# A change to a kernel

A Trainium2 kernel in raw Bass. Each change is traced through the code before it is run; then its result is given, and at the end why.

## The inputs

From the reference program:

~~~python
D_MODEL = 1024
BATCH = 1
SEQ = 512
DEPTH = 2
N_EVEN = (DEPTH + 1) // 2
N_ODD = DEPTH // 2
GDN_HEAD_DIM = 128
GDN_WIDTH = D_MODEL // 2
GDN_HEADS = GDN_WIDTH // GDN_HEAD_DIM
CONV_K = 4
CHUNK = 64
S5_WIDTH = D_MODEL - GDN_WIDTH
S5_GROUP = 16
S5_GROUPS = S5_WIDTH // S5_GROUP
S5_STATE = 64
SB_HEAD_DIM = 128
SB_HEADS = D_MODEL // SB_HEAD_DIM
QBLOCK = 128
FFN_HIDDEN = -(-8 * D_MODEL // (3 * 256)) * 256
EVEN_IN = 4 * GDN_WIDTH + 2 * GDN_HEADS + S5_WIDTH
NORM_EPS = 1e-6
kernel_name = "hybrid_gdn_s5_stickbreak_adaln"
~~~

The reference program's inputs, by name, type and shape:

~~~text
x: float32 [1, 512, 1024]
c: float32 [1, 1024]
ada_w: float32 [2, 1024, 6144]
ada_b: float32 [2, 6144]
norm_mix_w: float32 [2, 1024]
norm_ffn_w: float32 [2, 1024]
ffn_w_in: float32 [2, 1024, 5632]
ffn_w_out: float32 [2, 2816, 1024]
hy_w_in: float32 [1, 1024, 2568]
hy_conv_w: float32 [1, 4, 1536]
hy_a_log: float32 [1, 4]
hy_dt_bias: float32 [1, 4]
hy_head_norm_w: float32 [1, 128]
s5_lam_re: float32 [1, 32, 64]
s5_lam_im: float32 [1, 32, 64]
s5_log_dt: float32 [1, 32]
s5_b_re: float32 [1, 32, 64, 16]
s5_b_im: float32 [1, 32, 64, 16]
s5_c_re: float32 [1, 32, 16, 64]
s5_c_im: float32 [1, 32, 16, 64]
s5_d: float32 [1, 512]
s5_glu_w: float32 [1, 512, 512]
s5_glu_b: float32 [1, 512]
hy_w_out: float32 [1, 1024, 1024]
sb_w_in: float32 [1, 1024, 3072]
sb_w_out: float32 [1, 1024, 1024]
final_norm_w: float32 [1024]
~~~

## The kernel

This version passes the check below. Parts that the changes do not touch are left out, as marked.

~~~python
from contextlib import ExitStack
import numpy as np
import concourse.bass as bass
from concourse import mybir
F32 = mybir.dt.float32
F32R = mybir.dt.float32r
I32 = mybir.dt.int32
ALU = mybir.AluOpType
ACT = mybir.ActivationFunctionType
AX = mybir.AxisListType
P = 128
T = 512
D = 1024
KT = D // P
TT = T // P
F = 2816
W = 512
NH = 4
# ... lines 19 to 26 left out
B_U, B_QKV, B_Z, B_GLU, B_OUT0, B_FF0 = 0, 4, 16, 20, 24, 32
# ... lines 28 to 50 left out
def trunk(nc, x, c, ada_w, ada_b, norm_mix_w, norm_ffn_w, ffn_w_in, ffn_w_out, hy_w_in, hy_conv_w,
# ... lines 52 to 55 left out
    with ctx:
        base = -(-nc.sbuf_base // 64) * 64
        def at(name, offset, shape, dt=F32):
            return nc.alloc_sbuf_tensor_at(name, shape, dt, offset=base + round(offset * KB))
# ... lines 60 to 73 left out
        ada_first = [at(f"ada_first{g}", o, [P, 4, D]) for g, o in enumerate((48, 96, 138, 80))]
# ... lines 75 to 98 left out
        ys_hi, ys_lo = at("ys_hi", 154, [P, 4, T], F32R), at("ys_lo", 182, [P, 4, T], F32R)
        ada0_in = [at(f"ada0_in{s}", 178 + 4 * s, [P, 1024]) for s in range(2)]
        ada0_acc = [at("ada0_acc0", 186, [P, 1024]), at("ada0_acc1", 194.5, [P, 1024])]
        conv = at("conv", 96, [P, 3, NH, T])
        z_act = at("z_act", 170, [P, NH, T])
# ... lines 104 to 111 left out
        o_n, o_z = gdn("o_n", 120), at("o_z", 128, [P, NH, T])
        mo_hi, mo_lo = at("mo_hi", 72, [P, NH, T], F32R), at("mo_lo", 80, [P, NH, T], F32R)
        sb_qk = at("sb_qk", 144, [P, 2, 4, T])
# ... lines 115 to 120 stand in the diff
        ident_r, below_r = at("ident_r", 118, [P, P], F32R), at("below_r", 118.5, [P, P], F32R)
        out_tok = at("out_tok", 64, [P, TT, D])
        cursor = [190.0]
# ... lines 124 to 127 left out
        ident, ones, triu, tril, below = (small(n, [P, P])
                                          for n in ("ident", "ones", "triu", "tril", "below"))
        bd_lower = small("bd_lower", [P, P])
        level = [small(f"level{i}", [P, P]) for i in range(3)]
        tmp = [small(f"tmp{i}", [P, T]) for i in range(2)]
        S = at("S", 194.5, [P, NH, P])
        sq = small("sq", [P, T])
        skip = at("skip", 194.5, [GH, G, GH])
        sq_sum = small("sq_sum", [P, T])
        diag = small("diag", [P, TT, P])
        vec_a, vec_b = at("vec_a", 174.0, [96, P]), at("vec_b", 174.5, [93, P])
        ba_row = at("ba_row", 136, [8, T])
# ... lines 140 to 142 left out
        c_col, c_act = small("c_col", [P, 8]), small("c_act", [P, 8])
# ... lines 144 to 146 left out
        ba = small("ba", [P, TT, 8])
        beta, g_log, gc, gc_exp, k_fac, s_fac = (small(n, [P, TT, NH]) for n in (
            "beta", "g_log", "gc", "gc_exp", "k_fac", "s_fac"))
        g_t = [at(f"g_t{i}", 177.5 + 0.0625 * i, [P, TT, NH]) for i in range(2)]
# ... lines 151 to 154 left out
        bd_upper = small("bd_upper", [P, P])
        lam = at("lam", 184, [P, 12, PAIRS])
        q_pw = at("q_pw", 200.5, [P, 2, SC, PAIRS])
# ... lines 158 to 163 stand in the diff
        TAP_BANKS, W_BANKS = (1, 7, 4, 5), (5, 7, 4)
        CONV, NMIX, NFFN, NFIN, GLUB, HNW = 0, 48, 64, 80, 88, 92
        banks = ctx.enter_context(nc.psum_tensor("banks", [P, 8, T], F32))
        bank = [banks[:, i, :] for i in range(8)]
# ... lines 168 to 174 left out
        block_done, block_free = sem("block_done"), sem("block_free")
        x_in, vec_in, c_in, lam_in, bc_in, gdn_in = (sem(n) for n in (
# ... lines 177 to 179 left out
        vec_t, vec_ready, c_ready = sem("vectors_turned"), sem("vectors_ready"), sem("c_ready")
# ... lines 181 to 183 left out
        first_ld = [sem(f"ada_first{g}_loaded") for g in range(8)]
# ... lines 185 to 187 left out
        sq_zero, shift_sum = sem("square_sums_zeroed"), sem("shift_columns_summed")
        ada_used, mod_sum, mod_done = sem("ada_tiles_used"), sem("mod_summed"), sem("mod_ready")
        sq_done, sq_added, ss_done = sem("squares_ready"), sem("squares_added"), sem("mean_square_ready")
# ... lines 191 to 208 left out
        g_done, gc_sum, gc_diff, gates = (sem(n) for n in (
# ... lines 210 to 232 left out
        g_abs, g_ln, beta_done, o_red, oz_done, glu_hi = (sem(n) for n in (
# ... lines 234 to 260 left out
        def _(sp):
# ... lines 262 to 273 left out
            def ada0_tile(part, t):
                n = 8 * part + t
                if n >= 18:
                    sp.wait_ge(ada_used, n - 1)
                src = ada_w[0].rearrange("(p t) n -> p t n", t=8)[:, t, part * D:(part + 1) * D]
                sp.dma_start(ada0_in[n % 2][:, :], src).then_inc(ada0_ld[n % 2], 16)
# ... lines 280 to 284 left out
            for g in range(8):
                rows = ada_w[0].rearrange("(p t) n -> p t n", t=8)[:, 2 * (g % 4):2 * (g % 4) + 2, :]
                sp.dma_start(ada_first[g // 2][:, 2 * (g % 2):2 * (g % 2) + 2, :],
# ... lines 288 to 296 left out
            for t in range(4):
                sp.wait_ge(block_free, B_U + t + 1)
# ... lines 299 to 308 left out
            for t in range(8):
                ada0_tile(2, t)
                if t % 4 == 3:
# ... lines 312 to 324 stand in the diff
                for t in range(8):
                    ada0_tile(part, t)
            for i in range(SC):
# ... lines 328 to 383 left out
        def _(pe):
# ... lines 385 to 388 left out
            def gemm(b, s, j, rhs_hi, rhs_lo, k_tiles=KT, width=256, units=1, last_tile=None):
# ... lines 390 to 392 left out
                for k in range(k_tiles):
                    if last_tile is not None and k == k_tiles - 1:
                        pe.wait_ge(block_free, last_tile)
# ... lines 396 to 400 left out
            def four_blocks(slot, unit, rhs_hi, rhs_lo, k_tiles=KT, first=False):
                for s in range(2):
                    slot_ready(slot + s)
                    for j in range(2):
                        r = 2 * s + j
                        if not first:
                            pe.wait_ge(block_free, unit + r - 3)
                        gemm(r, s, j, rhs_hi, rhs_lo, k_tiles)
            def as_tiles_come(slot, unit, n, pair, halves_of):
                slot_ready(slot)
                if unit > 0:
                    for two in range(2):
                        pe.wait_ge(block_free, unit + two - 3)
# ... lines 414 to 421 left out
            def norm(n, mods=()):
                def mod_columns(part):
                    for k in range(KT):
                        last = pe.matmul(bank[3][:, 8 * part + k:8 * part + k + 1],
                                         ada1_acc[:, (part % 3) * D + k * P:(part % 3) * D + (k + 1) * P],
                                         ones[:, 0:1], start=True, stop=True)
                    return last
                pe.wait_ge(sq_added, 8 * (n + 1))
                for c_ in range(TT):
                    last = pe.matmul(bank[6][:, c_:c_ + 1], sq_sum[:, c_ * P:(c_ + 1) * P],
                                     ones[:, 0:1], start=True, stop=True)
                last.then_inc(ss_done, 1)
                if mods:
                    pe.wait_ge(ada_used, 64)
                    mod_columns(mods[0])
                pe.wait_ge(diag_done, n + 1)
                pe.matmul(bank[6][:, :], ones[:, :], diag[:, :, :].rearrange("p c i -> p (c i)"),
# ... lines 439 to 443 left out
            def mod_parts(part, accs, n_used, b=7):
                for n, acc in enumerate(accs):
                    pe.wait_ge(ada_used, n_used[n])
                    for k in range(KT):
                        m = 8 * (part + n) + k
                        last = pe.matmul(bank[b][:, m:m + 1], acc[:, k * P:(k + 1) * P], ones[:, 0:1],
                                         start=True, stop=True)
                last.then_inc(mod_sum, 1)
            pe.wait_ge(consts, 1)
            pe.wait_ge(dt_done, 1)
            for n in range(3):
                last = pe.transpose(bank[5][:, 16 * n:16 * n + 16], lam_raw[:, n, :], ident[0:16, 0:16])
            last.then_inc(lam_t, 1)
            def shift_tile(t):
                pe.wait_ge(first_ld[t // 2], 16)
                if t == 0:
                    pe.wait_ge(c_ready, 1)
# ... lines 461 to 470 stand in the diff
                    pe.wait_ge(x_done, k - 3)
                for t in range(TT):
                    last = pe.transpose(bank[k % 4][:, t * P:(t + 1) * P], x_tok[:, t, k * P:(k + 1) * P],
                                        ident[:, :])
                last.then_inc(x_t, 1)
                if k == 3:
                    shift_tile(0)
                    shift_tile(1)
            shift_tile(2)
            shift_tile(3)
            for k in range(KT):
# ... lines 482 to 484 left out
                    pe.wait_ge(xn_done, k - 3)
                for t in range(TT):
# ... lines 487 to 498 stand in the diff
            as_tiles_come(0, B_U, 0, (0, 1), lambda w_: w_[:, :].rearrange("p (k two m) -> p k two m", k=KT, two=2))
            pe.wait_ge(lam_exp, 1)
# ... lines 501 to 509 left out
            for part, b in enumerate((4, 6)):
                for q in range(4):
                    last = pe.transpose(bank[b][:, q * P:(q + 1) * P], c_raw[:, part, q, :], ident[:, :])
            last.then_inc(c_t, 1)
            def ba_turned():
                pe.wait_ge(c_done, 1)
                for t in range(TT):
                    last = pe.transpose(bank[6][:, 300 + 8 * t:308 + 8 * t], ba_row[:, t * P:(t + 1) * P],
                                        ident[0:8, 0:8])
# ... lines 519 to 522 left out
            def w_turned(first, n):
                pe.wait_ge(wt_done, 2)
                pe.wait_ge(ba_copied, 1)
                for q in range(first, first + n):
# ... lines 527 to 531 left out
                    for r in range(4):
                        i = 4 * (q % 4) + r
                        last = pe.transpose(bank[W_BANKS[q % 3]][:, r * P:(r + 1) * P],
                                            src[:, i, :, :].rearrange("p j h -> p (j h)"), ident[:, :])
                    last.then_inc(wt_t_done, 1)
            def blocks_then(slot, unit, then):
                for s in range(2):
                    slot_ready(slot + s)
                    for j in range(2):
                        r = 2 * s + j
                        pe.wait_ge(block_free, unit + r - 3)
                        gemm(r, s, j, hn_hi, hn_lo)
                        if r in then:
                            then[r]()
            blocks_then(2, B_QKV, {0: lambda: w_turned(0, 3), 1: after_second, 2: lambda: w_turned(6, 2)})
            pe.wait_ge(w_done, 8)
            pe.wait_ge(g_abs, 1)
# ... lines 549 to 559 left out
            def squares_summed(w_, heads):
                for hd in heads:
                    pe.wait_ge(qk_sq, NH * w_ + hd + 1)
                    for c_ in range(TT):
                        last = pe.matmul(bank[6 - w_][:, TT * hd + c_:TT * hd + c_ + 1],
                                         tmp_o[hd % 2][:, c_ * P:(c_ + 1) * P], ones[:, 0:1],
                                         start=True, stop=True)
                    last.then_inc(qk_sum, 1)
            def taps():
                pe.wait_ge(bb_done, 1)
                pe.wait_ge(v_done, 1)
                pe.wait_ge(g_abs, 1)
                pe.wait_ge(both_done, 1)
                pe.wait_ge(p_done, 4)
                pe.wait_ge(block_free, B_QKV + 6)
# ... lines 575 to 583 left out
            def gate_sums():
                pe.wait_ge(k_done, 4)
                pe.wait_ge(g_done, 1)
# ... lines 587 to 599 stand in the diff
            def product(name, hd, f, n=TT):
                q, b, _ = gp(name, hd)
                if q >= 4:
# ... lines 603 to 606 left out
            def turn(name, hd, src):
                product(name, hd, lambda o, c_: pe.transpose(o, src[:, hd, c_, :], ident[:, :]))
# ... lines 609 to 656 left out
                pe.wait_ge(x0_done, hd + 1)
                mul("x1", hd, DbT, X)
            for hd in range(NH):
# ... lines 660 to 667 stand in the diff
                mul("x2", hd, DaT, X)
# ... lines 669 to 674 stand in the diff
                mul("x3", hd, DbT, X)
            pe.wait_ge(ys_done, 1)
            pe.wait_ge(mod_done, 3)
# ... lines 678 to 702 left out
            for c_ in range(TT):
                for hd in range(NH):
                    if c_ == 0:
# ... lines 706 to 710 left out
                        pe.wait_ge(block_free, B_OUT0)
# ... lines 712 to 766 left out
            def ffn(layer, slot, unit, n):
                for half, n_f in enumerate(HALVES):
                    def hidden_blocks(i, s):
                        slot_ready(slot + 2 * i + s)
                        for two in range(2):
                            r = 2 * s + two
                            pe.wait_ge(block_free, unit + 4 * i + r - 3)
# ... lines 774 to 794 left out
                    if layer == 1 and half == 1:
                        for m in range(KT):
                            s = m % 4
                            slot_ready(slot + m)
                            pe.wait_ge(block_free, unit + 2 * m - 3)
# ... lines 800 to 804 left out
                    with pe.Fori(0, 2) as i:
                        for s in range(4):
                            slot_ready(slot + 4 * i + s)
                            pe.wait_ge(block_free, unit + 8 * i + 2 * s - 3)
# ... lines 809 to 814 left out
            def project(p_, m):
# ... lines 816 to 819 left out
                pe.wait_ge(block_free, unit - 1)
# ... lines 821 to 837 left out
            def scores(hd):
                if hd % 2 == 0:
                    pe.wait_ge(block_free, B_SB + 3 * hd + 6)
# ... lines 841 to 873 left out
            def first_heads(m):
# ... lines 875 to 877 left out
                pe.wait_ge(block_free, B_OUT1 + m - 1)
# ... lines 879 to 942 left out
            pe.wait_ge(sq_added, 8 * 4 + KT - 1)
            sum_squares(sq_sum, 7).then_inc(ss_done, 1)
            to_tokens(KT - 1)
            pe.wait_ge(sq_done, 8 * 4)
            sum_squares(sq, 6).then_inc(ss_done, 1)
        @block.scalar
        def _(act):
            count = [0]
            def step(ins):
                count[0] += 1
                ins.then_inc(act_step, 1)
                act.wait_ge(act_step, count[0])
# ... lines 955 to 965 left out
            act.dma_start(vec_a[:, :], ada_b.rearrange("l (k p) -> (l k) p", p=P)).then_inc(vec_in, 16)
            act.dma_start(vec_b[NMIX:NMIX + 16, :], norm_mix_w.rearrange("l (k p) -> (l k) p", p=P))\
               .then_inc(vec_in, 16)
            act.dma_start(vec_b[NFFN:NFFN + 16, :], norm_ffn_w.rearrange("l (k p) -> (l k) p", p=P))\
               .then_inc(vec_in, 16)
            act.wait_ge(lam_in, 48)
            act.activation(lam_raw[:, 2, :].rearrange("i (two p) -> i two p", two=2),
                           lam_raw[:, 3, 0:2].unsqueeze(2).to_broadcast([16, 2, GP]), ACT.Exp).then_inc(dt_done, 1)
            act.dma_start(vec_b[NFIN:NFIN + 8, :], final_norm_w.rearrange("(k p) -> k p", p=P))\
               .then_inc(vec_in, 16)
            act.dma_start(vec_b[GLUB:GLUB + 4, :], s5_glu_b[0].rearrange("(k p) -> k p", p=P))\
               .then_inc(vec_in, 16)
            act.dma_start(vec_b[HNW:HNW + 1, :], hy_head_norm_w).then_inc(vec_in, 16)
            act.dma_start(vec_b[CONV:CONV + 48, :], hy_conv_w[0].rearrange("j (b p) -> (j b) p", p=P))\
               .then_inc(vec_in, 16)
            act.wait_ge(c_in, 16)
            act.activation(c_act[:, :], c_col[:, :], ACT.Silu).then_inc(c_ready, 1)
# ... lines 983 to 996 left out
            act.activation(rstd[:, :], ss[:, :], ACT.Sqrt, bias=EPS_C, scale=1.0 / D).then_inc(sd_done, 1)
# ... lines 998 to 1005 left out
            for t in range(TT):
                act.activation(x_tok[:, t, :], x_tok[:, t, :], ACT.Copy, scale=rstd[:, t:t + 1]).then_inc(xn_tok, 1)
# ... lines 1008 to 1014 left out
            def hi(n, s, width=2048, first=False):
                act.wait_ge(raw_in[s], raw_value(n))
                if not first:
                    act.wait_ge(block_done, 2 * (n - 1))
                act.activation(whi[s][:, 0:width], raw[s][:, 0:width], ACT.Copy).then_inc(hi_done, 1)
# ... lines 1020 to 1025 left out
            def norm_hi(n, shift, tiles=range(KT)):
                for k in tiles:
                    act.wait_ge(h_scaled, 8 * n + k + 1)
                    act.activation(hn_hi[:, k, :], tmp[k % 2][:, :], ACT.Identity,
                                   bias=mod[:, shift + k:shift + k + 1]).then_inc(hi_norm, 1)
# ... lines 1031 to 1033 left out
            def square(value, n, m, i=None):
                at_ = m if i is None else m + 4 * i
                act.wait_ge(block_free, value)
                act.wait_ge(sq_added, 8 * n + at_)
                act.activation(sq[:, :], h[:, at_, :], ACT.Square).then_inc(sq_done, 1)
            act.wait_ge(h_scaled, 1)
            for k in range(KT):
                act.activation(hn_hi[:, k, :], x_n[:, k, :], ACT.Identity, bias=mod[:, k:k + 1],
                               scale=n_scale[:, k:k + 1]).then_inc(hi_norm, 1)
# ... lines 1043 to 1046 left out
            act.activation(neg_a[:, :], neg_a[:, :], ACT.Exp).then_inc(neg_a_done, 1)
            for r in range(4):
                act.wait_ge(block_done, B_U + r + 1)
                act.activation(u_perm[:, r, :, :], perm(bank[r]), ACT.Copy).then_inc(block_free, 1)
# ... lines 1051 to 1054 left out
            def squares(n):
# ... lines 1056 to 1059 left out
                act.activation(tmp_o[hd % 2][:, :], conv[:, w_, hd, :], ACT.Square).then_inc(qk_sq, 1)
            def qkv(i):
                def tap(r):
                    act.wait_ge(block_done, B_QKV + 4 * i + r + 1)
                    if i == 0 and r == 0:
                        act.wait_ge(u_out, 64)
                    w3 = vb[:, CONV + 36 + r + 4 * i:CONV + 37 + r + 4 * i]
                    act.activation(conv[:, i, r, :], bank[r], ACT.Identity, scale=w3).then_inc(conv_tap, 1)
                def silu(r):
                    act.wait_ge(block_free, B_QKV + 4 * i + r + 1)
                    act.activation(conv[:, i, r, :], conv[:, i, r, :], ACT.Silu).then_inc(silu_done, 1)
                def squares_of_last(r):
                    if i > 0:
                        squares(4 * (i - 1) + r)
                        squares(4 * (i - 1) + r + 1)
                tap(0)
                if i == 0:
                    w_copied(0, 3)
                tap(1)
                squares_of_last(0)
                silu(0)
                hi_at(4, i, 2, 0)
                if i == 0:
                    w_copied(3, 3)
                tap(2)
                silu(1)
                if i == 0:
                    w_copied(6, 2)
                tap(3)
                squares_of_last(2)
                silu(2)
                hi_at(5, i, 2, 1)
                silu(3)
# ... lines 1093 to 1098 left out
            qkv(0)
            for q in range(4):
                act.wait_ge(p_sum, q + 1)
                dst = (s_re, s_im)[q // 2]
# ... lines 1103 to 1112 stand in the diff
                for par in range(2):
# ... lines 1114 to 1125 stand in the diff
                q, b, _ = gp(name, hd)
                act.wait_ge(gdn_done, q + 1)
                act.activation(dst[:, hd, :, :], bank[b].rearrange("p (c i) -> p c i", c=TT), func)\
                   .then_inc(drained[q % 4], 1)
            def drain_scaled(name, hd, dst, scale):
                q, b, _ = gp(name, hd)
                act.wait_ge(gdn_done, q + 1)
                for c_ in range(TT):
                    last = act.activation(dst[:, hd, c_, :], bank[b][:, c_ * P:(c_ + 1) * P], ACT.Copy,
                                          scale=scale[:, hd, c_:c_ + 1])
                last.then_inc(drained[q % 4], 1)
            for hd in range(NH):
                act.wait_ge(dec_raw, hd + 1)
                act.activation(dec[:, hd, :, :], dec[:, hd, :, :], ACT.Exp).then_inc(dec_exp, 1)
                drain("gr", hd, qdT, ACT.Exp)
# ... lines 1141 to 1143 left out
            for r in range(4):
                act.wait_ge(block_done, B_Z + 4)
                act.activation(z_act[:, r, :], bank[r], ACT.Silu).then_inc(block_free, 1)
            hi(10, 0, 1024)
            hi(11, 1, 1024)
# ... lines 1149 to 1164 left out
            for r in range(4):
# ... lines 1166 to 1168 left out
                act.activation(tmp[r % 2][:, :], bank[r], ACT.Sigmoid,
                               bias=vb[:, GLUB + r:GLUB + r + 1]).then_inc(block_free, 1)
# ... lines 1171 to 1180 left out
            for hd in range(NH):
# ... lines 1182 to 1184 left out
                act.activation(tmp_o[hd % 2][:, :], bank[hd], ACT.Square).then_inc(o_sq_done, 1)
            act.wait_ge(o_eps, 1)
            act.activation(o_rn[:, :, :], o_ss[:, :, :], ACT.Sqrt).then_inc(o_root, 1)
# ... lines 1188 to 1197 left out
            def ffn(layer, slot, unit, n):
                act.preload_act_table(ACT.Silu)
                hidden = FT * layer
                for half, n_f in enumerate(HALVES):
                    with act.Fori(0, n_f // 2) as i:
                        for s in range(2):
                            m = hidden + 2 * i + s
                            act.wait_ge(block_done, unit + 4 * i + 2 * s + 1)
                            act.activation(tmp[0][:, :], bank[2 * s], ACT.Silu).then_inc(gate_act, 1)
# ... lines 1207 to 1235 left out
            def projected(p_, m):
# ... lines 1237 to 1239 left out
                if kind < 2:
                    act.activation(sb_qk[:, kind, n + j, :], bank[b], ACT.Copy,
                                   scale=float(P) ** -0.5 if kind == 0 else 1.0).then_inc(block_free, 1)
                else:
                    act.activation(sb_v[:, 2 * j:2 * j + 2, n:n + 2, :],
                                   bank[7 - j].rearrange("p (t h d) -> p t h d", t=2, h=2), ACT.Copy)\
                       .then_inc(block_free, 1)
# ... lines 1247 to 1250 left out
            def scores(hd):
# ... lines 1252 to 1256 left out
                act.activation(e_b[:, :], e_b[:, :], ACT.Exp).then_inc(sbe, 1)
                act.wait_ge(sbe, hd + 1)
                act.activation(e_b[:, :], e_b[:, :], ACT.Ln, bias=ONE_C).then_inc(sb_spe, 1)
# ... lines 1260 to 1264 left out
            def weights_of(hd):
                act.wait_ge(sb_w, hd + 1)
                act.activation(w_b[:, :], w_b[:, :], ACT.Exp).then_inc(sb_p, 1)
# ... lines 1268 to 1296 left out
            hi(68, 0, 1536)
            softplus_hi(7)
            weights_of(6)
            hi(69, 1, 1536)
            weights_of(7)
# ... lines 1302 to 1317 stand in the diff
            act.activation(rstd[:, :], ss[:, :], ACT.Sqrt, bias=EPS_C, scale=1.0 / D).then_inc(sd_done, 1)
            act.wait_ge(fin_rstd, 1)
            act.activation(out_tok[:, 3, :], out_tok[:, 3, :], ACT.Copy, scale=rstd[:, 3:4]).then_inc(tok_act, 1)
        @block.vector
        def _(dve):
            count = [0]
            def step(ins):
                count[0] += 1
                ins.then_inc(dve_step, 1)
                dve.wait_ge(dve_step, count[0])
            TTO, TS, STT = dve.tensor_tensor, dve.tensor_scalar, dve.scalar_tensor_tensor
            MUL, ADD, SUB, MAX, MIN = ALU.mult, ALU.add, ALU.subtract, ALU.max, ALU.min
# ... lines 1330 to 1335 left out
            step(TS(L(2), L(2), -87.0, 87.0, MAX, MIN))
            step(TS(L(4), L(2), 1.0 / float(np.log(2)), ROUND, MUL, ADD))
            step(TS(L(4), L(4), ROUND, None, SUB))
            step(STT(L(5), L(4), -LN2_1, L(2), MUL, ADD))
            step(STT(L(5), L(4), -LN2_2, L(5), MUL, ADD))
            step(TS(L(6), L(5), 1.0 / 7, 1.0, MUL, ADD))
            for n in range(6, 0, -1):
                step(STT(L(6), L(6), 1.0 / n, L(5), MUL, MUL))
                step(TS(L(6), L(6), 1.0, None, ADD))
            step(TS(L(7).bitcast(I32), L(4), 127.0, 8388608.0, ADD, MUL))
            step(TTO(L(6), L(6), L(7), MUL))
            step(TS(L(4), L(3), 1.0 / TWO_PI, ROUND, MUL, ADD))
            step(TS(L(4), L(4), ROUND, None, SUB))
# ... lines 1349 to 1351 left out
            step(TS(L(8), L(5), -PI_BELOW, PI_BELOW, MAX, MIN))
            step(TS(L(7), L(5), float(np.pi / 2), None, ADD))
            step(TS(L(9), L(7), PI_BELOW, TWO_PI, ALU.is_gt, MUL))
            step(TTO(L(7), L(7), L(9), SUB))
            TS(L(7), L(7), -PI_BELOW, PI_BELOW, MAX, MIN).then_inc(lam_exp, 1)
            step(TTO(L(9), L(0), L(0), MUL))
            step(TTO(L(4), L(1), L(1), MUL))
            step(TTO(L(9), L(9), L(4), ADD))
            step(dve.reciprocal(L(9), L(9)))
# ... lines 1361 to 1367 stand in the diff
                if n < 16:
                    dve.wait_ge(first_ld[n // 2], 16)
                    src = ada_first[n // 4][:, n % 4, :]
# ... lines 1371 to 1378 stand in the diff
                        .then_inc(ada_used, 1)
            def mod_parts(n, part, parts=2):
                dve.wait_ge(mod_sum, n + 1)
                c_ = slice(8 * part, 8 * (part + parts))
                b = 3 if n in (2, 4) else 7
                TTO(mod[:, c_], bank[b][:, c_], ada_bias[:, c_], ADD).then_inc(mod_done, 1)
            def add_square(n, k):
                dve.wait_ge(sq_done if n else x_done, (8 * (n - 1) + k + 1) if n else k + 1)
                TTO(sq_sum[:, :], sq_sum[:, :], sq[:, :], ADD).then_inc(sq_added, 1)
            def lo(n, s, width=2048):
                dve.wait_ge(hi_done, n + 1)
                TTO(wlo[s][:, 0:width], raw[s][:, 0:width], whi[s][:, 0:width].bitcast(F32), SUB)\
                    .then_inc(lo_done, 1)
            def lo_half(n, half):
                dve.wait_ge(hi_done, n + 1)
                s, c_ = n % 2, slice(1024 * half, 1024 * half + 1024)
                return TTO(wlo[s][:, c_], raw[s][:, c_], whi[s][:, c_].bitcast(F32), SUB)
            def norm_diag(n):
                dve.wait_ge(sd_done, n + 1)
                step(dve.reciprocal(rstd[:, :], rstd[:, :]))
                TTO(diag[:, :, :], ident[:, :].unsqueeze(1).to_broadcast([P, TT, P]), bc(rstd[:, :], P), MUL)\
                    .then_inc(diag_done, 1)
            def norm_apply(n, scale_w, shift, slot=None):
# ... lines 1402 to 1412 left out
                def rest(k):
                    dve.wait_ge(hi_norm, 8 * n + k + 1)
                    STT(hn_lo[:, k, :], tmp[k % 2][:, :], mod[:, shift + k:shift + k + 1],
                        hn_hi[:, k, :].bitcast(F32), ADD, SUB).then_inc(hn_done, 1)
# ... lines 1417 to 1443 left out
            for src, by, dst, n in ((1, 1, 2, 1), (1, 2, 3, 2), (1, 4, 5, 4)):
# ... lines 1445 to 1451 left out
                step(TTO(dr, dr, t0, SUB))
# ... lines 1453 to 1465 left out
            step(TTO(bb_re[:, :, :], bb_re[:, :, :], t0, SUB))
# ... lines 1467 to 1472 left out
            def w_rows(part, half):
                a_, b_, dst, op = ((pr, pi, wt_re, SUB), (pi, pr, wt_im, ADD))[part]
                ii = slice(8 * half, 8 * half + 8)
                def b4(x_):
                    return x_[:, ii, :].unsqueeze(2).to_broadcast([P, 8, SC, GH])
                def p4(x_):
                    return x_[:, ii, :].unsqueeze(3).to_broadcast([P, 8, SC, GH])
                d_ = dst[:, ii, :, :]
                t_ = wt_t[:, :].rearrange("p (i j h) -> p i j h", i=8, j=SC)
                if part and not half:
                    dve.wait_ge(wt_done, 1)
                step(TTO(t_, b4(bb_im), p4(b_), MUL))
                step(TTO(d_, b4(bb_re), p4(a_), MUL))
                last = TTO(d_, d_, t_, op)
                if half:
# ... lines 1488 to 1494 stand in the diff
            dve.tensor_copy(ada_bias[:, :], bank[7][:, 96:192])
            dve.tensor_copy(vb[:, :], bank[7][:, 192:285]).then_inc(vec_ready, 1)
            for t in range(4, 8):
                ada0_tile(1, t)
            dve.wait_ge(shift_sum, 1)
            lo(0, 0)
# ... lines 1501 to 1506 left out
            for k in range(KT):
                if k >= 2:
                    dve.wait_ge(hn_done, k - 1)
                TS(tmp[k % 2][:, :], x_n[:, k, :], n_scale[:, k:k + 1], mod[:, k:k + 1], MUL, ADD)\
                    .then_inc(h_scaled, 1)
                dve.wait_ge(hi_norm, k + 1)
                dve.wait_ge(h_scaled, k + 1)
                TTO(hn_lo[:, k, :], tmp[k % 2][:, :], hn_hi[:, k, :].bitcast(F32), SUB).then_inc(hn_done, 1)
# ... lines 1515 to 1520 stand in the diff
            lo(2, 0)
            lo(3, 1)
# ... lines 1523 to 1539 left out
            def conv_block(i, r):
                dve.wait_ge(conv_tap, 4 * i + r + 1)
                for s in range(1, 4):
                    w_ = CONV + 12 * (3 - s) + 4 * i + r
                    d_ = conv[:, i, r, s:T]
                    last = STT(d_, bank[r][:, 0:T - s], vb[:, w_:w_ + 1], d_, MUL, ADD)
                    if s < 3:
                        step(last)
                last.then_inc(block_free, 1)
                if r == 1:
                    lo(4 + 2 * i, 0)
                if r == 3:
                    lo(5 + 2 * i, 1)
# ... lines 1553 to 1560 left out
            step(dve.tensor_copy(ba[:, :, :], bank[6][:, 300:332].rearrange("p (c n) -> p c n", c=TT)))
            dve.wait_ge(gdn_in, 32)
            dve.wait_ge(neg_a_done, 1)
            a4 = ba[:, :, NH:2 * NH]
            step(TTO(a4, a4, dt_b[:, :].unsqueeze(1).to_broadcast([P, TT, NH]), ADD))
            step(TS(g_t[0][:, :, :], a4, -1.0, None, MUL))
            TTO(g_t[0][:, :, :], g_t[0][:, :, :], a4, MAX).then_inc(g_abs, 1)
# ... lines 1568 to 1582 left out
            for t in range(2):
                ada0_tile(2, t)
            conv_block(1, 2)
# ... lines 1586 to 1602 stand in the diff
            step(TTO(skip[:, :, :], skip[:, :, :], ident[0:GH, 0:GH].unsqueeze(1).to_broadcast([GH, G, GH]), MUL))
            TTO(m_in[0:GH, :, 0:GH], m_in[0:GH, :, 0:GH], skip[:, :, :], ADD).then_inc(skip_done, 1)
            dve.wait_ge(skip_done, 1)
            for r in range(1, 4):
# ... lines 1607 to 1612 stand in the diff
            dve.wait_ge(qk_sum, 2 * NH)
            TS(q_eps[:, :, :].rearrange("p h c -> p (h c)"), bank[6][:, 0:16], EPS, P * EPS, ADD, MUL)\
                .then_inc(q_cols, 1)
            step(TS(k_root[:, :, :].rearrange("p h c -> p (h c)"), bank[5][:, 0:16], EPS, None, ADD))
            step(dve.reciprocal(k_gain[:, :, :], k_root[:, :, :]))
            dve.wait_ge(beta_done, 1)
            step(TTO(k_gain[:, :, :], k_gain[:, :, :], beta[:, :, :].rearrange("p c h -> p h c"), MUL))
            TS(k_minus[:, :, :], k_gain[:, :, :], -1.0, None, MUL).then_inc(k_cols, 1)
            for t in range(4):
                ada0_tile(4, t)
# ... lines 1623 to 1628 left out
            for hd in range(NH):
                src, _ = product("gr", hd)
                for c_ in range(TT):
                    last = TS(dec[:, hd, c_, :], src[:, c_, :], gc[:, c_, hd:hd + 1], 0.0, SUB, MIN)
# ... lines 1633 to 1636 left out
            for t in range(4, 6):
                ada0_tile(4, t)
# ... lines 1639 to 1649 left out
            for t in range(6, 8):
                ada0_tile(4, t)
            for hd in range(NH):
                wait_drained(dve, "gr", hd)
# ... lines 1654 to 1660 stand in the diff
            for hd in range(NH):
                src, free = product("l", hd)
                TTO(Da[:, hd, :, :], src, bd_lower[:, :].unsqueeze(1).to_broadcast([P, TT, P]), MUL)\
                    .then_inc(free, 1)
                wait_drained(dve, "l", hd)
                TTO(X[:, hd, :, :], ident[:, :].unsqueeze(1).to_broadcast([P, TT, P]), Da[:, hd, :, :], SUB)\
                    .then_inc(x0_done, 1)
            def onto(name, dst, op):
# ... lines 1669 to 1680 stand in the diff
            TTO(ys_lo[:, :, :], y_s5[:, :, :, :].rearrange("p k j c -> p k (j c)"),
                ys_hi[:, :, :].bitcast(F32), SUB).then_inc(ys_done, 1)
            onto("x3", X, ADD)
            for r in range(4):
                dve.wait_ge(block_free, B_GLU + r + 1)
                TTO(y_s5[:, r, :, :], y_s5[:, r, :, :], tmp[r % 2][:, :].rearrange("p (j c) -> p j c", j=SC),
                    MUL).then_inc(glu_mul, 1)
            for lv in range(3):
# ... lines 1689 to 1692 left out
                if lv == 0:
                    for r in range(4):
                        dve.wait_ge(glu_hi, r + 1)
                        TTO(perm(ys_lo[:, r, :]), y_s5[:, r, :, :], perm(ys_hi[:, r, :].bitcast(F32)), SUB)\
                            .then_inc(mix_s5, 1)
                if lv < 2:
                    onto(f"xc{lv}", X, SUB)
                onto(f"xtc{lv}", XT, SUB)
                if lv < 2:
                    lo(12 + lv, lv)
# ... lines 1703 to 1732 left out
            for hd in range(NH):
                dve.wait_ge(mo_hi_done, hd + 1)
                TTO(mo_lo[:, hd, :], o_z[:, hd, :], mo_hi[:, hd, :].bitcast(F32), SUB).then_inc(mo_done, 1)
            def residual(value, b, gate, m, units=1):
                dve.wait_ge(block_done, value)
                STT(h[:, m, :], bank[b], mod[:, bass.ds(gate + m, 1)], h[:, m, :], MUL, ADD)\
                    .then_inc(block_free, units)
# ... lines 1740 to 1747 left out
            def ffn(layer, slot, unit, n, gate):
                hidden = FT * layer
                for half, n_f in enumerate(HALVES):
# ... lines 1751 to 1754 left out
                    def hidden_tiles(i, with_ada):
                        for s in range(2):
# ... lines 1757 to 1759 left out
                            dve.wait_ge(block_free, unit + 4 * i + 2 * s)
# ... lines 1761 to 1763 left out
                            TTO(ff_lo[:, 2 * i + s, :], tmp[1][:, :], ff_hi[:, 2 * i + s, :].bitcast(F32), SUB)\
                                .then_inc(block_free, 2)
                            if with_ada:
                                dve.wait_ge(ada1_ld[s], 64 * half + 16 * i)
                                dve.wait_ge(ada_used, 46 + 8 * half + s + 2 * i)
                                STT(ada1_acc[:, :], ada1_in[s][:, :], c_act[:, bass.ds(i * 2 + (s - 2), 1)],
                                    ada1_acc[:, :], MUL, ADD).then_inc(ada_used, 1)
# ... lines 1771 to 1780 left out
                    else:
                        for m in range(KT):
                            residual(unit + 2 * m + 2, m % 4, gate, m, units=2)
                            if final:
                                if m >= 2:
                                    dve.wait_ge(fin_t, m - 1)
                                dve.wait_ge(block_free, unit + 2 * m + 2)
# ... lines 1788 to 1806 left out
            def softplus_lo(hd):
                dve.wait_ge(sb_hi, hd + 1)
                TTO(sp_lo[:, :], e_b[:, :], sp_hi[:, :].bitcast(F32), SUB).then_inc(sb_lo, 1)
            def exponents(hd):
# ... lines 1811 to 1813 left out
                TTO(w_b[:, :], zb[hd % 2][:, :], flat[:, 3 * T:3 * T + 1280], SUB).then_inc(sb_w, 1)
            def out_lo(hd):
                dve.wait_ge(sbo_hi, hd + 1)
                TTO(ff_lo[:, hd, :], bank[hd % 2], ff_hi[:, hd, :].bitcast(F32), SUB).then_inc(sbo_done, 1)
            def next_lo(p_, kind):
                if p_ < 4:
                    n = 56 + 3 * p_ + kind
                    lo(n, n % 2)
# ... lines 1822 to 1843 left out
            lo(68, 0, 1536)
# ... lines 1845 to 1847 left out
            lo(69, 1, 1536)
            exponents(7)
            first_heads(4)
            out_lo(6)
# ... lines 1852 to 1859 stand in the diff
                    dve.wait_ge(block_done, B_OUT1 + 8 + (m + 1) // 2)
                last = STT(h[:, m, :], bank[(m, 13 - m)[m >= 6]], mod[:, 64 + m:65 + m], h[:, m, :], MUL, ADD)
                if m < 2:
# ... lines 1863 to 1871 stand in the diff
            step(dve.tensor_copy(ss[:, :], bank[7][:, 0:TT]))
            dve.wait_ge(ss_done, 6)
# ... lines 1874 to 1878 left out
            for t in range(3):
                TS(out_tok[:, t, :], out_tok[:, t, :], rstd[:, t:t + 1], None, MUL).then_inc(tok_dve, 1)
        @block.gpsimd
        def _(pool):
            count = [0]
            def step(ins):
                count[0] += 1
                ins.then_inc(pool_step, 1)
                pool.wait_ge(pool_step, count[0])
            MUL, ADD, SUB = ALU.mult, ALU.add, ALU.subtract
# ... lines 1889 to 1892 left out
            pool.memset(ONE_C, 1.0)
            pool.memset(sq_sum[:, 0:KT], 0.0).then_inc(sq_zero, 1)
            pool.memset(ones[:, :], 1.0)
            step(pool.memset(ident[:, :], 0.0))
            select(ident[:, :], [[-1, P]], 0, 1, ALU.not_equal, 1.0).then_inc(consts, 1)
# ... lines 1898 to 1932 left out
            pool.wait_ge(shift_sum, 1)
# ... lines 1934 to 2003 left out
            for half in range(2):
                with pool.Fori(1, 5) as i:
                    for s in range(2):
                        pool.wait_ge(ada_used, 45 + 8 * half + s + 2 * i)
# ... lines 2008 to 2029 left out
~~~

## The check

Each version is built for the chip and then run in the instruction-level simulator with its race detector on. The run must end, and the outputs must be finite and agree with the reference within bounds. A version can fail by a data race, a semaphore race, a deadlock, NaN or inf, wrong values, a read of memory that it has not written, or a refusal by the build. The simulator fills memory that was never written with NaN and refuses most reads of bytes that still belong to an earlier tile.

## Change 1, to the kernel above

~~~diff
--- before.py
+++ after.py
@@ -115,6 +115,7 @@
         sb_v = at("sb_v", 160, [P, TT, 4, P])
         zb = [at("zb0", 168, [P, 1280]), at("zb1", 136, [P, 1280])]
         e_b = at("e_b", 173, [P, 1280])
+        sq_b = at("sq_b", 173, [P, T])
         sp_hi, sp_lo = at("sp_hi", 178, [P, 1280], F32R), at("sp_lo", 183, [P, 1280], F32R)
         w_b = at("w_b", 112, [P, 1280])
         ones_r, tril_r = at("ones_r", 117, [P, P], F32R), at("tril_r", 117.5, [P, P], F32R)
@@ -158,6 +159,7 @@
         g_tq = at("g_tq", 176.0, [P, 4, PAIRS])
         bb_t = at("bb_t", 175.0, [P, PAIRS, GH])
         both_re, both_im = at("both_re", 112, [P, PAIRS, 48]), at("both_im", 115, [P, PAIRS, 48])
+        sq_two = [sq, sq_b]
         tmp_o = [sq, diag[:, :, :].rearrange("p c i -> p (c i)")]
         assert base + cursor[0] * KB <= nc.sbuf_usable_end, cursor
         EPS_C, ONE_C = cst[:, 0:1], cst[:, 1:2]
@@ -312,13 +314,14 @@
                     load_slot(8 + t // 4, t // 4, cols(w, 256 * (6 + t // 4))(t // 4))
             for t in range(2):
                 ada0_tile(3, t)
+            for t in range(2, 7):
+                ada0_tile(3, t)
             sp.wait_ge(k_done, 8)
             sp.wait_ge(skip_done, 1)
             for j in range(1, SC):
                 sp.dma_start(m_in[j * GH:(j + 1) * GH, :, j * GH:P],
                              m_in[0:GH, :, 0:P - j * GH]).then_inc(m_done, 16)
-            for t in range(2, 8):
-                ada0_tile(3, t)
+            ada0_tile(3, 7)
             for s in range(2):
                 load_slot(10 + s, s, cols(s5_glu_w[0], 256 * s, k=4)(s))
             for part in range(4, 6):
@@ -461,10 +464,8 @@
                     pe.wait_ge(sq_zero, 1)
                     pe.matmul(bank[4][:, 0:KT], ones[:, :], sq_sum[:, 0:KT], start=True, stop=False)
                 for k in range(KT):
-                    last = pe.matmul(bank[4][:, k:k + 1], ada_first[t // 4][:, t % 4, k * P:(k + 1) * P],
-                                     c_act[:, t:t + 1], start=False, stop=t == 7 and k == KT - 1)
-                if t == 7:
-                    last.then_inc(shift_sum, 1)
+                    pe.matmul(bank[4][:, k:k + 1], ada_first[t // 4][:, t % 4, k * P:(k + 1) * P],
+                              c_act[:, t:t + 1], start=False, stop=False)
             pe.wait_ge(x_in, 16 * TT)
             for k in range(KT):
                 if k >= 4:
@@ -487,12 +488,14 @@
                     last = pe.transpose(bank[k % 4][:, t * P:(t + 1) * P], x_tok[:, t, k * P:(k + 1) * P],
                                         ident[:, :])
                 last.then_inc(xn_t, 1)
-            for t in range(4, 8):
-                shift_tile(t)
-                if t == 5:
-                    pe.wait_ge(vec_in, 16 * 7)
-                    pe.transpose(bank[7][:, 96:192], vec_a[:, :], ident[0:96, 0:96])
-                    pe.transpose(bank[7][:, 192:285], vec_b[:, :], ident[0:93, 0:93]).then_inc(vec_t, 1)
+            pe.wait_ge(vec_in, 16 * 7)
+            pe.transpose(bank[7][:, 96:192], vec_a[:, :], ident[0:96, 0:96])
+            pe.transpose(bank[7][:, 192:285], vec_b[:, :], ident[0:93, 0:93]).then_inc(vec_t, 1)
+            pe.wait_ge(ada_used, 8)
+            for k in range(KT):
+                last = pe.matmul(bank[4][:, k:k + 1], ada0_acc[0][:, k * P:(k + 1) * P], ones[:, 0:1],
+                                 start=False, stop=k == KT - 1)
+            last.then_inc(shift_sum, 1)
             pe.wait_ge(vec_ready, 1)
             mod_parts(1, ada0_acc[1:2], (16,))
             pe.wait_ge(xn_done, KT)
@@ -587,13 +590,13 @@
                 gl = g_log[:, :, :].rearrange("p c h -> p (c h)")
                 pe.matmul(bank[7][:, 340:356], triu[:, :], gl, start=True, stop=True)
                 pe.matmul(bank[7][:, 356:372], ones[:, :], gl, start=True, stop=True).then_inc(gc_sum, 1)
-            def after_first():
-                squares_summed(0, (2, 3))
+            def after_third():
+                squares_summed(1, (0, 1))
                 gate_sums()
             blocks_then(4, B_QKV + 4, {2: lambda: squares_summed(0, (0, 1))})
             taps()
             pe.wait_ge(k_done, 2)
-            blocks_then(6, B_QKV + 8, {0: after_first, 2: lambda: squares_summed(1, (0, 1))})
+            blocks_then(6, B_QKV + 8, {0: lambda: squares_summed(0, (2, 3)), 2: after_third})
             pe.wait_ge(gc_diff, 1)
             blocks_then(8, B_Z, {0: lambda: squares_summed(1, (2, 3)),
                                  2: lambda: mod_parts(2, ada0_acc, (24, 32))})
@@ -660,8 +663,6 @@
                 wait_drained(pe, "d2", hd)
                 mul("d4", hd, DbT, Db)
                 mul("d4t", hd, Db, DbT)
-            pe.wait_ge(block_free, B_Z + 4)
-            mod_parts(4, ada0_acc, (40, 48), 3)
             for hd in range(NH):
                 wait_drained(pe, "d4t", hd)
                 wait_drained(pe, "x1", hd)
@@ -669,6 +670,8 @@
             for hd in range(NH):
                 wait_drained(pe, "d4", hd)
                 mul("d8t", hd, Da, DaT)
+            pe.wait_ge(block_free, B_Z + 4)
+            mod_parts(4, ada0_acc, (40, 48), 3)
             for hd in range(NH):
                 wait_drained(pe, "d8t", hd)
                 wait_drained(pe, "x2", hd)
@@ -1103,10 +1106,6 @@
                 act.activation(dst[:, 8 * (q % 2):8 * (q % 2) + 8, :],
                                bank[4 + q].rearrange("p (i c) -> p i c", c=NC), ACT.Copy).then_inc(p_done, 1)
             qkv(1)
-            act.wait_ge(g_abs, 1)
-            step(act.activation(g_t[0][:, :, :], g_t[0][:, :, :], ACT.Exp, scale=-1.0))
-            act.activation(g_t[0][:, :, :], g_t[0][:, :, :], ACT.Ln, bias=ONE_C).then_inc(g_ln, 1)
-            act.activation(beta[:, :, :], ba[:, :, 0:NH], ACT.Sigmoid).then_inc(beta_done, 1)
             act.wait_ge(m_zero, 1)
             for q, b in enumerate(TAP_BANKS):
                 act.wait_ge(k_sum, q + 1)
@@ -1114,12 +1113,16 @@
                     rows = slice(32 * par, 32 * par + GH)
                     act.activation(m_pair[0:GH, 4 * q:4 * q + 4, par, :],
                                    bank[b][rows, :].rearrange("p (g m) -> p g m", g=4), ACT.Copy).then_inc(k_done, 1)
+            act.wait_ge(g_abs, 1)
+            step(act.activation(g_t[0][:, :, :], g_t[0][:, :, :], ACT.Exp, scale=-1.0))
+            act.activation(g_t[0][:, :, :], g_t[0][:, :, :], ACT.Ln, bias=ONE_C).then_inc(g_ln, 1)
+            act.activation(beta[:, :, :], ba[:, :, 0:NH], ACT.Sigmoid).then_inc(beta_done, 1)
+            act.preload_act_table(ACT.Silu)
+            qkv(2)
             act.wait_ge(gc_diff, 1)
             act.activation(gc_exp[:, :, :], gc[:, :, :], ACT.Exp)
             act.activation(k_fac[:, :, :], k_fac[:, :, :], ACT.Exp)
             act.activation(s_fac[:, :, :], s_fac[:, :, :], ACT.Exp).then_inc(gates, 1)
-            act.preload_act_table(ACT.Silu)
-            qkv(2)
             act.wait_ge(k_cols, 1)
             act.activation(k_root[:, :, :], k_root[:, :, :], ACT.Sqrt).then_inc(k_root_done, 1)
             def drain(name, hd, dst, func=ACT.Copy):
@@ -1302,16 +1305,19 @@
             out_hi(6)
             hi(70, 0, 1024)
             out_hi(7)
+            act.preload_act_table(ACT.Sqrt)
             hi(71, 1, 1024)
             for m in range(KT):
                 if m < 2:
                     act.wait_ge(out_added, m + 1)
                 else:
                     act.wait_ge(block_free, B_OUT1 + 6 + m - 1)
-                act.wait_ge(sq_added, 8 * 3 + m)
-                act.activation(sq[:, :], h[:, m, :], ACT.Square).then_inc(sq_done, 1)
-                if m % 4 == 3:
-                    hi(72 + m // 4, m // 4)
+                act.wait_ge(sq_added, 8 * 3 + max(m - 1, 0))
+                act.activation(sq_two[m % 2][:, :], h[:, m, :], ACT.Square).then_inc(sq_done, 1)
+                if m == 4:
+                    hi(72, 0)
+                if m == 6:
+                    hi(73, 1)
             norm(3, 72)
             ffn(1, 72, B_FF1, 3)
             act.wait_ge(fin_ss, 1)
@@ -1361,7 +1367,7 @@
             def ada0_tile(part, t):
                 n = 8 * part + t
                 acc = ada0_acc[part % 2]
-                if n == 8:
+                if n == 4:
                     dve.wait_ge(c_ready, 1)
                 if t == 0 and part % 2 == 0 and part > 0:
                     dve.wait_ge(mod_sum, part // 2)
@@ -1371,8 +1377,8 @@
                 else:
                     dve.wait_ge(ada0_ld[n % 2], 16 * (n // 2 - 7))
                     src = ada0_in[n % 2][:, :]
-                if t == 0:
-                    TS(acc[:, :], src, c_act[:, t:t + 1], None, MUL).then_inc(ada_used, 9 if n == 8 else 1)
+                if t == 0 or n == 4:
+                    TS(acc[:, :], src, c_act[:, t:t + 1], None, MUL).then_inc(ada_used, 5 if n == 4 else 1)
                 else:
                     dve.wait_ge(ada_used, n)
                     STT(acc[:, :], src, c_act[:, t:t + 1], acc[:, :], MUL, ADD)\
@@ -1488,7 +1494,8 @@
                     last.then_inc(wt_done, 1)
                 else:
                     step(last)
-            w_rows(0, 0)
+            for t in range(4, 8):
+                ada0_tile(0, t)
             for t in range(4):
                 ada0_tile(1, t)
             dve.wait_ge(vec_t, 1)
@@ -1515,6 +1522,7 @@
             dve.wait_ge(ba_split, 1)
             TTO(w_ba_lo[:, :, :], w_ba[:, :, :], w_ba_hi[:, :, :].bitcast(F32), SUB).then_inc(ba_split, 1)
             lo(1, 1)
+            w_rows(0, 0)
             w_rows(0, 1)
             w_rows(1, 0)
             w_rows(1, 1)
@@ -1586,17 +1594,12 @@
             for t in range(2, 4):
                 ada0_tile(2, t)
             conv_block(1, 3)
+            for t in range(4, 8):
+                ada0_tile(2, t)
             dve.wait_ge(g_ln, 1)
             step(STT(g_t[1][:, :, :], a4, 0.0, g_t[0][:, :, :], MAX, ADD))
             STT(g_log[:, :, :], g_t[1][:, :, :], -1.0,
                 neg_a[:, :].unsqueeze(1).to_broadcast([P, TT, NH]), MUL, MUL).then_inc(g_done, 1)
-            for t in range(4, 8):
-                ada0_tile(2, t)
-            dve.wait_ge(gc_sum, 1)
-            step(dve.tensor_copy(gc[:, :, :], bank[7][:, 340:356].rearrange("p (c n) -> p c n", c=TT)))
-            dve.tensor_copy(s_fac[:, :, :], bank[7][:, 356:372].rearrange("p (c n) -> p c n", c=TT))
-            TTO(k_fac[:, :, :], bank[7][:, 356:372].rearrange("p (c n) -> p c n", c=TT), gc[:, :, :], SUB)\
-                .then_inc(gc_diff, 1)
             conv_block(2, 0)
             dve.wait_ge(skip_in, 16)
             dve.wait_ge(k_done, 8)
@@ -1607,6 +1610,11 @@
                 for t in range(2):
                     ada0_tile(3, 2 * (r - 1) + t)
                 conv_block(2, r)
+            dve.wait_ge(gc_sum, 1)
+            step(dve.tensor_copy(gc[:, :, :], bank[7][:, 340:356].rearrange("p (c n) -> p c n", c=TT)))
+            dve.tensor_copy(s_fac[:, :, :], bank[7][:, 356:372].rearrange("p (c n) -> p c n", c=TT))
+            TTO(k_fac[:, :, :], bank[7][:, 356:372].rearrange("p (c n) -> p c n", c=TT), gc[:, :, :], SUB)\
+                .then_inc(gc_diff, 1)
             for t in range(6, 8):
                 ada0_tile(3, t)
             mod_parts(1, 2)
@@ -1654,7 +1662,7 @@
                 TTO(qdT[:, hd, :, :], qdT[:, hd, :, :], cq[:, hd, :, :], MUL).then_inc(qd_done, 1)
             lo(10, 0, 1024)
             lo(11, 1, 1024)
-            for t in range(4):
+            for t in range(2):
                 ada0_tile(5, t)
             dve.wait_ge(scan_done, 1)
             dve.memset(sq_sum[:, :], 0.0).then_inc(sq_added, 8)
@@ -1669,12 +1677,16 @@
                 for hd in range(NH):
                     src, free = product(name, hd)
                     TTO(dst[:, hd, :, :], dst[:, hd, :, :], src, op).then_inc(free, 1)
-            for t in range(4, 8):
+            for t in range(2, 4):
                 ada0_tile(5, t)
             onto("x1", X, ADD)
+            for t in range(4, 6):
+                ada0_tile(5, t)
             for hd in range(NH):
                 src, free = product("d4t", hd)
                 dve.tensor_copy(DaT[:, hd, :, :], src).then_inc(free, 1)
+            for t in range(6, 8):
+                ada0_tile(5, t)
             onto("x2", X, ADD)
             mod_parts(2, 4)
             dve.wait_ge(ys_hi_done, 1)
@@ -1852,8 +1864,12 @@
             first_heads(5)
             lo(70, 0, 1024)
             out_lo(7)
-            lo(71, 1, 1024)
+            def added(m):
+                dve.wait_ge(sq_done, 8 * 2 + m + 1)
+                TTO(sq_sum[:, :], sq_sum[:, :], sq_two[m % 2][:, :], ADD).then_inc(sq_added, 1)
             for m in range(KT):
+                if m == 2:
+                    lo(71, 1, 1024)
                 if m % 2 == 0:
                     dve.wait_ge(out_done, m // 2 + 1)
                 else:
@@ -1863,9 +1879,10 @@
                     last.then_inc(out_added, 1)
                 else:
                     last.then_inc(block_free, 1)
-                add_square(3, m)
-                if m == 3:
-                    lo(72, 0)
+                if m > 0:
+                    added(m - 1)
+            added(KT - 1)
+            lo(72, 0)
             norm(3, NFFN + 8, 72, 73)
             ffn(1, 72, B_FF1, 3, 88)
             dve.wait_ge(ss_done, 5)
~~~

### Trace

1. The hunks in order:
 - `sq_b` is added at 173 KB, [P, T], 2 KB, over `e_b` (173 to 178); `sq_two = [sq, sq_b]`.
 - SP: loads of part 3 tiles 2 to 6 move ahead of `wait_ge(k_done, 8)`, `wait_ge(skip_done, 1)` and the `m_in` copies; tile 7 stays behind.
 - PE: `shift_tile` loses its final increment; tiles 4 to 7 of part 0 leave PE, and `ada0_acc[0]` is summed into bank 4 after `ada_used >= 8`.
 - PE: `gate_sums` moves from block 0 to block 2 of the third qkv group; `mod_parts(4, ...)` moves after `d8t`.
 - ACT: the g_ln and beta group moves after the tap copies; `qkv(2)` moves before the `gc_diff` wait; squares before norm 3 alternate two buffers.
 - DVE: tiles n = 4..7 are accumulated; `w_rows(0, 0)` moves later; the gc block moves after the `conv_block(2, r)` loop; part 5 tiles are spread out; `added(m)` trails by one; `lo(71)` and `lo(72)` move.

2. Shift path: does `ada_used` still count correctly? Before, n == 8 gave 9. Now n = 4 gives 5, n = 5 waits `ada_used >= 5` and gives 6, n = 7 gives 8, and n = 8 (t == 0) gives 9. Totals agree. Source for n = 4: `first_ld[2]`, `ada_first[1][:, 0, :]`; for n = 7: `first_ld[3]`, `ada_first[1][:, 3, :]`. SP fills `ada_first[g // 2][:, 2 * (g % 2):...]`, so g = 2 gives `ada_first[1]` columns 0:2. The index matches.

3. Is the accumulator free? `ada0_acc[0]` is at 186 to 190; n = 4 writes it with TS, so no unwritten bytes are read. `lam` is at 184, [P, 12, PAIRS]. With PAIRS = 16, 12*16*4 = 768 bytes, ending at 184.75. `ada0_in` starts at 178, two slots of 4 KB, ending at 186. `lam` lies within slot 1 (182 to 186), whose first load is n = 17, and `ys_lo` is later. The next use of acc 0 is part 2, t = 0: `wait_ge(mod_sum, 1)`. `mod_sum` 1 comes from PE's `mod_parts(1, ...)`, which PE issues after the shift matmuls read acc 0. TensorE matmuls complete in program order, as the Trainium skill's TensorE page states, so the overwrite is ordered.

4. Bank 4 accumulation. The first matmul covers columns 0:8 with `start=True`; tiles 0 to 3 add; the final eight matmuls use `start=False` with the last `stop` true. The sum over partitions of acc times ones equals the sum over tiles 4 to 7. Does something else open a group in bank 4 between? Transposes of x use banks 0 to 3; the vector transposes use bank 7 and `lam` uses bank 5. Nothing printed does. `c_act` is awaited at n == 4 by `c_ready`.

5. Who frees `ada_first` tiles 4 to 7? Formerly PE read them and `shift_sum` followed. Now DVE reads them, and `shift_sum` follows `ada_used >= 8`, so anything waiting on `shift_sum` is still covered. The first region `ada_first[0]` is read by PE earlier and `ada_first[1]` by DVE. A wait of SP on `ada_used` for slot reuse is not weakened: values 5 to 8 were formerly skipped, and any wait of 9 or more keeps its meaning. A wait on `ada_used` of at most 8 meant n = 8 done before; `if n >= 18: wait_ge(ada_used, n - 1)` is at least 17.

6. `w_rows(0, 0)` moved. It ran before `ada0_tile(1, t)`; it writes `wt_t` and `wt_re`. Now it follows `lo(1, 1)` and precedes `w_rows(0, 1)`, so its order among the `w_rows` calls on DVE is unchanged. Its inputs `bb_re`, `bb_im`, `pr` and `pi` must survive longer. Tails: `bb_t` at 175, `g_tq` at 176, `vec_a` at 174 are not its inputs. The powers `pr, pi` have no printed address, but the remaining w_rows parts read these already in the same place, except half 0 of part 0; part 1, half 0 reads `pr[:, 0:8]` and `pi[:, 0:8]` and both `bb` tensors. Every input it reads is therefore still read there after it.

7. Does PE deadlock on `ada_used >= 8`? DVE's n = 4..7 need only `first_ld[2..3]` and `c_ready`. DVE then runs part 1 tiles 0 to 3, waits `vec_t`, which PE gives before its `ada_used` wait, then `vec_ready`, tiles 4 to 7, and `shift_sum`. No cycle appears.

8. SP hunk: tiles n = 26..30 now load before `k_done >= 8`. n = 26 needs `ada_used >= 25`, n = 30 needs `ada_used >= 29`, meaning tile 28 (part 3, t = 4) is consumed. DVE consumes part 3 tiles in `for r in range(1, 4)`: t = 0, 1 at r = 1, t = 2, 3 at r = 2, t = 4, 5 at r = 3. Before that loop DVE has `wait_ge(skip_in, 16)`, `wait_ge(k_done, 8)`, then `skip_done`. None of these needs SP's later `m_in` copies. The `skip_in` load may be elsewhere. DVE's `conv_block(2, 1)` to `(2, 3)` need PE units, whose weights load ahead as slot 8 in SP order before these tiles. `conv_block(2, 2)` precedes tiles t = 4; n = 30 waits for tile t = 4, done after `conv_block(2, 2)`. PE needs slots 6 and 7 for that, loaded before. PE also goes through `after_third`, which needs `gate_sums`.

9. Does `gate_sums` cycle? It waits `k_done >= 4` and `g_done`. It sits after block r = 2 of the third group, in which `squares_summed(1, (0, 1))` waits `qk_sq >= 6`. Those squares are issued by `squares_of_last` in `qkv(2)`: `squares(4)`, `squares(5)` after `tap(1)`. ACT reaches `qkv(2)` after `g_abs` and `k_done`. `g_done` on DVE needs `g_ln`, from ACT before `qkv(2)`. DVE gives `g_done` before `conv_block(2, 0)`. `g_ln` now waits for ACT's tap copies, needing PE `taps()`; `taps` waits `block_free >= B_QKV + 6`, served by `conv_block(1, 1)`, earlier on DVE. PE's later blocks in group 5 to 8 need `conv_block(1, r)`, before `g_ln`. It closes.

10. ACT: `silu(3)` of `qkv(2)` waits `block_free >= B_QKV + 12`, given by `conv_block(2, 3)`, now before the gc block. `tap(3)` needs PE block 3, after `after_third`, which needs only `g_done`. The gc block needs `gc_sum`, then ACT's `gc_diff` wait follows `qkv(2)`. PE `wait_ge(gc_diff, 1)` follows the blocks. `squares_summed(1, (2, 3))` comes in B_Z, and squares 6 and 7 come in ACT's `squares_of_last(2)`. DVE between: tiles 3/4, 3/5 inside the loop need SP loads n = 28, 29, which come before `skip_done`-gated copies. Good.

11. Bank 7 columns 340:372, bank 6 and bank 5. `gate_sums` writes bank 7; DVE reads after `gc_sum`. `squares_summed(0, ..)` writes bank 6 and `squares_summed(1, ..)` bank 5; DVE reads them after `qk_sum >= 8`. Does PE write bank 7 while DVE reads? The next PE write to bank 7 is `mod_parts(2, ...)` in B_Z, after `gc_diff`. The taps also use bank 7, and `gate_sums` formerly waited `k_done >= 4` for it, and still does. `TAP_BANKS` holds bank 5 as its last entry, drained at `k_done` 7 and 8, while `squares_summed(1, ..)` writes bank 5 with the wait only `qk_sq`. ACT is in order: `squares(4)` is issued after all tap copies, and the `qk_sq` increment of a later ACT instruction follows them on the strict FIFO. Bank 4 is copied likewise.

12. Buffers of moved ACT work: `g_t` at 177.5 to 177.625, `k_fac` and `s_fac` are small tensors. `g_t[0]` is written earlier by DVE (`g_abs`) and read later now, until DVE's `g_t[1]`. Who else writes 177.5? `z_act` at 170, 8 KB, reaches 178; it is written after `block_done >= B_Z + 4`, which PE reaches after `gc_diff`, itself after `g_done`. Closed. Part 2 tiles 4 to 7 now precede `g_ln`: they need SP loads, which precede the part 3 ones and whose reuse waits are on DVE's own tiles.

13. PE's moved `mod_parts(4, ada0_acc, (40, 48), 3)` needs all of part 5: n = 47. DVE gives t = 2, 3 before `onto("x1")`, 4, 5 after, 6, 7 after the `d4t` copies, all before `onto("x2")`. PE's call is after `d8t` and before `x3` products: no cycle, since DVE's `x1` and `d4t` need only earlier PE work. It writes bank 3, columns 32 to 47.

14. Does bank 3 collide there? Product banks come from `gp(name, hd)`, left out. The `product` function waits on `drained` of slot q - 4, so bank use rotates over four slots. `block_free >= B_Z + 4` guards bank 3 against z reads, and DVE's `mod_parts(2, 4)` reads bank 3 after `onto("x2")`. The next PE user of bank 3 printed is `norm`'s or glu blocks, after `wait_ge(mod_done, 3)`. That stays.

15. The final squares. `sq_b` at 173 to 175 shares bytes with `e_b` (173 to 178), also `sb_v` (160 to 168) and `zb0` (168 to 173) end below it. Last readers of `e_b`: `softplus_lo(7)` on DVE, `softplus_hi(7)` on ACT, and perhaps PE or `exponents`. ACT writes `sq_b` at m = 1 after `out_added >= 2`, which DVE increments after `out_lo(7)` and `exponents(7)`, later than `softplus_lo(7)` on its queue. So both are ordered through a waited semaphore. Does anything else occupy 173 to 175 then? FFN buffers or weights of the next layer could; ACT `hi(71, 1, 1024)` uses whi slots, whose addresses are left out.

16. Counts: `added(m)` waits `sq_done >= 17 + m`; ACT at m waits `sq_added >= 24 + max(m - 1, 0)`. m = 2 needs 25, meaning `added(0)` done with `sq`, so the overwrite is safe. m = 7 needs 30. DVE at m = 1: `out_added` 2 then `added(0)` needs square 0, which needed `out_added` 1. At m = 0, base 24: `sq_added >= 24` comes from earlier increments on DVE. DVE m = 2 needs `lo(71)`, waiting `hi_done >= 72`; ACT's `hi(71)` precedes the loop. PE output blocks m = 2 need slot 71 only after. `hi(72)` at m == 4 waits `block_done >= 142`: slot 70's blocks; PE advances by `lo` of 70 and 71, both issued by DVE before m = 2 finishes. `hi(73)` at m == 6 waits `block_done >= 144`, units up to B_OUT1 end, with slot 71's blocks done by PE; the last output blocks need DVE's `lo(71)` at m = 2. ACT at m = 6 waits only on `hi(73)` after its square, and DVE m = 7 does not depend on it except through `added(6)`, already issued. `lo(72)` after all is fine: `hi(72)` was issued at m = 4.

17. Does `preload_act_table(ACT.Sqrt)` matter? It adds no data access; Square and Copy follow, and the Trainium skill says cheap functions sit in every set.

18. Forecast: no fault follows from the printed lines. The riskiest new access is ACT writing `sq_b` over `e_b`, closed by `act.wait_ge(out_added, m + 1)` behind `out_lo(7)`; the unseen layout of 173 to 175 KB and the hidden bank table for moved `mod_parts` leave some doubt. A pass is expected.

Verdict before the run: it passes the check (chance of passing: 73 in 100).

### Result

The version failed with a data race.

~~~text
RaceCondition: Single-core race (core 0)
READ(sq_sum_157) without proper synchronization with prior op WRITE(sq_sum_157) which is DVE instruction #647, but this READ is only synchronized with DVE instructions through #646.
Prior Instruction I-8530 : DVE TensorTensor wait:S[squares_ready]>=17 out=[dt.float32@sq_sum_157_set:[[512, 128], [1, 512]]] in=[dt.float32@sq_sum_157_set:[[512, 128], [1, 512]], dt.float32@sq_155_set:[[512, 128], [1, 512]]] op=AluOpType.add  update:S[squares_added]++1
Current Instruction I-8536 : DVE TensorTensor wait:S[squares_ready]>=18 out=[dt.float32@sq_sum_157_set:[[512, 128], [1, 512]]] in=[dt.float32@sq_sum_157_set:[[512, 128], [1, 512]], dt.float32@sq_b_134_set:[[512, 128], [1, 512]]] op=AluOpType.add  update:S[squares_added]++1
~~~

## Trying a fix

The message names two DVE adds on `sq_sum`. The prior one, #647, waits `squares_ready` >= 17, reads `sq` and adds one to `squares_added`: it is `added(0)`. The current one waits >= 18 and reads `sq_b`: it is `added(1)`, ordered only through #646. Each add reads the sum that the previous add wrote. Before the change, ACT's square m waited `sq_added >= 24 + m`, so its `sq_done` carried the completion of add m - 1. The new line `act.wait_ge(sq_added, 8 * 3 + max(m - 1, 0))` asks only 24 at m = 1, which add 0 has not yet raised. From m = 1 on, each square covers adds only up to m - 2. A repair must order add m after add m - 1. Waiting inside `added` for `sq_added >= 24 + m` mends all eight adds and keeps both square buffers, whereas a tighter ACT wait would undo them.

~~~diff
--- before.py
+++ after.py
@@ -1867,4 +1867,5 @@
             def added(m):
                 dve.wait_ge(sq_done, 8 * 2 + m + 1)
+                dve.wait_ge(sq_added, 8 * 3 + m)
                 TTO(sq_sum[:, :], sq_sum[:, :], sq_two[m % 2][:, :], ADD).then_inc(sq_added, 1)
             for m in range(KT):
~~~

Add m - 1 raises `sq_added` to 24 + m, exactly the awaited count, so every read of `sq_sum` follows the previous write. At m = 0 the value 24 is already required by ACT's first square. All awaited increments precede the wait on DVE, so it adds no cycle, and no space changes. What remains is a fault hidden behind this one, in the shifted `lo(71)`, `lo(72)` and `hi(73)` or in the left-out norm and feed-forward lines. A pass is likelier than not. Chance of passing: 80 in 100.

The patched version passed the check.

The pass confirms that the reported race is closed; the patched version was not run on a chip. The patch cures the fault and gives up no part of the change. Its "mends all eight adds" should be seven: add 0 already had 24 through ACT's first square. That "all awaited increments precede the wait on DVE" rests, for the first 24, on left-out lines. The check met no further fault.

## Why change 1 failed

A read-modify-write of `sq_sum` needs a semaphore chain to the previous one's completion; the message shows that DVE queue order does not count. In the passing kernel ACT's wait `sq_added >= 8 * 3 + m` supplied that chain through `sq_done`.

On the chip it is unclear. The Trainium skill's VectorE page says DRAIN does not make a same-engine read-after-write safe, but one intervening op removed the measured stale reads. `lo(71, 1, 1024)` and an STT stand between these adds. Only `added(KT - 1)` directly follows `added(6)`.

The trace in hindsight. Step 16 went wrong. It computed "m = 2 needs 25, meaning `added(0)` done with `sq`" and used the weakened wait only to guard the two square buffers. That count holds, but it left unchecked whether the DVE adds to `sq_sum` were ordered among themselves.

The printed code showed the gap: `TTO(sq_sum[:, :], sq_sum[:, :], ...)` reads what it writes, and its only wait is `sq_done`. The gap reaches the last square too: square 7 needs 30, while `added(6)` brings 31. Step 18's "no fault follows from the printed lines" falls with step 16. The kernel's own `step()` and `dve.wait_ge(ada_used, n)` before an accumulating STT show that such chains are waited on here; the patched version does the same in `added`.

Step 17 counts Square among the cheap functions in every set, but the filler functions that the page names there are relu, copy, identity and abs. Step 8 gives slot 8 to the blocks of `conv_block(2, 1)` to `(2, 3)`, but `blocks_then(6, B_QKV + 8, ...)` takes slots 6 and 7, as the step itself says later. Step 10 says that `after_third` needs only `g_done`; it also waits for `qk_sq` up to 6 and `k_done >= 4`, which step 9 had followed. No fault followed from these in the result.

To carry over. When a change double-buffers a producer by loosening its wait on the consumer's counter, check whether that wait also ordered the consumer's successive read-modify-writes of one accumulator; queue order on VectorE does not replace it.
